# A change to a kernel

A Trainium2 kernel in raw Bass. Each change is traced through the code before it is run; then its result is given, and at the end why.

## The inputs

From the reference program:

~~~python
D_MODEL = 1024
BATCH = 1
SEQ = 256
DEPTH = 1
D_MIX = D_MODEL
D_CONV = D_MIX // 2
D_RET = D_MIX - D_CONV
N_RET_HEADS = 4
RET_HEAD_DIM = D_RET // N_RET_HEADS
CONV_WIDTH = 31
CHUNK = 128
D_FF = ((8 * D_MODEL // 3 + 255) // 256) * 256
D_PLE = 256
ROPE_BASE = 10000.0
EPS = 1e-6
D_IN = 2 * D_CONV + 4 * D_RET
DEPTH_2 = 2
GRID_W = 64
CTX_LEN = 256
N_MIXERS = 2
HEAD_DIM = 64
DA_HEADS = D_MODEL // (2 * HEAD_DIM)
NA_HEADS = D_MODEL // HEAD_DIM
NA_WIN_ROWS = 8
NA_WIN_COLS = 16
D_FF_2 = ((8 * D_MODEL + 3 * 256 - 1) // (3 * 256)) * 256
ROPE_THETA = 10000.0
Q_BLOCK = 128
_drawn_inputs = setup_inputs
def setup_inputs(seed=0):
    out = dict(first_inputs(seed))
    for name, value in second_inputs(seed + 1).items():
        if name != "x":
            out[name + "_2"] = value
    return out
def setup_inputs(seed=0):
    import zlib
    import numpy as np
    out = dict(_drawn_inputs(seed))
    spreads = {}
    factors = {'mix_pre_norm': 4.377,
     'conv_dw_b': 4.599,
     'conv_ln_w': 8.0,
     'conv_ln_b': 8.0,
     'mix_post_norm': 7.416,
     'ffn_pre_norm': 7.502,
     'ffn_post_norm': 8.0,
     'ple_post_norm': 8.0,
     'ada_b_2': 4.408,
     'norm_mix_2': 8.0,
     'norm_ffn_2': 5.067,
     'da_lambda_q1_2': 7.526,
     'da_lambda_k1_2': 8.0,
     'da_subln_2': 8.0,
     'na_rpb_2': 200.0,
     'norm_final_2': 23.274}
    for name, (base, spread) in spreads.items():
        noise = np.random.default_rng([zlib.crc32(name.encode()), seed]).standard_normal(out[name].shape)
        drawn = base * np.exp(spread * noise) if base else spread * noise
        out[name] = __import__('jax').numpy.asarray(drawn.astype(out[name].dtype))
    for name, factor in factors.items():
        out[name] = (out[name] * factor).astype(out[name].dtype)
    return out
~~~

## The kernel

This version passes the check below. Parts that the changes do not touch are left out, as marked.

~~~python
from contextlib import ExitStack
import numpy as np
import concourse.bass as bass
from concourse import mybir
F32 = mybir.dt.float32
F32R = mybir.dt.float32r
BF16 = mybir.dt.bfloat16
ALU = mybir.AluOpType
ACT = mybir.ActivationFunctionType
AX_X = mybir.AxisListType.X
P = 128
D = 1024
KT = D // P
SEQ = 256
NT = 2 * SEQ
FF = 2816
FT = FF // P
EPS = 1e-6
HALF = 4
SLOTS = 4
CONV_W = 31
CONV_T = 4
RET_H = 4
DA_H = 8
NA_H = 16
LAM_INIT = 0.2
NEG = -1.0e37
PHASES = [("in_u", 4), ("in_f", 6), ("in_v", 2), ("out", 4), ("pp", 1), ("gu", 22), ("dn", 12), ("pg", 4)]
for _l in range(2):
    PHASES += [(f"q{_l}", 4), (f"k{_l}", 4), (f"v{_l}", 4), (f"wo{_l}", 4), (f"gu{_l}", 22), (f"dn{_l}", 12)]
class Phase:
    def __init__(self, name, step0, steps, pair0):
        self.name, self.step0, self.steps, self.pair0 = name, step0, steps, pair0
        self.per_pair = 3 if name.startswith("dn") else 1
        self.body = 1 if name == "pp" else 2 * self.per_pair
        self.iters = steps // self.body
        self.pairs = 0 if name == "pp" else steps // self.per_pair
def plan():
    out, step, pair = {}, 0, 0
    for name, steps in PHASES:
        out[name] = ph = Phase(name, step, steps, pair)
        step += steps
        pair += ph.pairs
    return out, step
PH, STEPS = plan()
UNITS = 2 * STEPS
PP0 = 2 * PH["pp"].step0
PP_ROW = 2 * PH["pg"].step0 - 2
PP_BANKS = (0, 1, 0, 7)
RET_BANKS = (0, 1, 0, 1)
Q0, QP0 = 2 * PH["q0"].step0, PH["q0"].pair0
V1 = 2 * PH["v1"].step0
CHUNKS, CHUNK = 4, 6
WOVEN = CHUNK * (CHUNKS - 1)
ATT0 = 3 * DA_H
AHEAD = 4
def chunk_unit(n):
    j, m, half = n // CHUNK, n % CHUNK // 2, n % 2
    return Q0 + 8 * m + 2 * j + half
def set_of(w):
    return 1 if w >= WOVEN and w % 2 else 0
CTX_TILES = (range(0, 3), range(3, 6), range(6, KT))
XL_COUNT = {"m0": 6 * KT, "f0": 8 * KT, "m1": 10 * KT, "f1": 11 * KT}
SPREAD = ["pre1", "post1", "fpre1", "fpost1", "ple1", "m0", "f0", "m1", "f1", "final"]
SUMMED = {"post1": "out", "fpost1": "dn", "ple1": "pg", "f0": "wo0", "m1": "dn0", "f1": "wo1", "final": "dn1"}
NORMS = ["pre1", "c0", "post1", "fpre1", "fpost1", "ple1", "m0", "f0", "m1", "f1", "final"]
PCOLS = [("mix_pre", KT), ("mix_post", KT), ("ffn_pre", KT), ("ffn_post", KT), ("ple_post", KT), ("final", KT),
         ("n_mix", 2 * KT), ("n_ffn", 2 * KT), ("ada_b", 96), ("conv_w", CONV_T * CONV_W), ("conv_b", CONV_T),
         ("ln_w", CONV_T), ("ln_b", CONV_T), ("subln", 1), ("lam", 256)]
PAT = {}
_at = 0
for _n, _w in PCOLS:
    PAT[_n] = (_at, _w)
    _at += _w
NPAR = _at
ADA_UNITS = 6 * D // P
ADA_SLOTS = 4
GU_LOOP = 7
ADA_WOVEN = {"out": (1, 2, 0, 2), "gu": (1, 2, 2, 2 * GU_LOOP), "gx": (3, 4, 2 + 2 * GU_LOOP, 3 * (PH["gu"].iters - GU_LOOP))}
# ... lines 80 to 86 stand in the diff
    ADA_WOVEN[_n] = (_per, _slots, _at, _per * PH[_n].pairs)
    _at += _per * PH[_n].pairs
ADA_EARLY = ADA_WOVEN["gu0"][2]
assert _at == 2 * ADA_UNITS and ADA_EARLY == 5 * KT
def ada_row(a):
    return a + (0 if a < 2 * KT or a >= 5 * KT else KT if a < 4 * KT else -2 * KT)
def section(l, part):
    return KT * ([0, 1, 4, 2, 3, 5][part] if l == 0 else part)
def last_tenant(name, s):
    last = None
    for other, (_, slots, a0, units) in ADA_WOVEN.items():
        if other == name:
            return last
        if s < slots:
            last = max(a for a in range(a0, a0 + units) if (a - a0) % slots == s)
def slot_tenants(name, s):
    n = 0
    for other, (_, slots, _, units) in ADA_WOVEN.items():
        if other == name:
            return n
        n += units // slots if s < slots else 0
def build(nc, wall, wada, cond, xin, pin, par, tab, tab_ret, tab_rope, tab_mask, rpb, out):
    with ExitStack() as ctx:
        sems = {}
        def S(name):
            if name not in sems:
                sems[name] = ctx.enter_context(nc.semaphore(name))
            return sems[name]
        base = nc.sbuf_base
        base = (base + 31) // 32 * 32
        limit = nc.sbuf_usable_end
        arena_bytes = (limit - base) // 32 * 32
        ctx.enter_context(nc.sbuf_tensor("arena", [P, arena_bytes // 4], F32))
        cursor = [base]
        def at(name, shape, offset, dt=F32):
            size = 4 * int(np.prod(shape[1:]))
            assert offset + size <= base + arena_bytes, (name, offset + size - base - arena_bytes)
            return nc.alloc_sbuf_tensor_at(name, shape, dt, offset=offset)
        def sb(name, shape, dt=F32):
            o = cursor[0]
            cursor[0] = (o + 4 * int(np.prod(shape[1:])) + 31) // 32 * 32
            return at(name, shape, o, dt)
        class Region:
            def __init__(self, offset, size):
                self.o, self.end = offset, offset + size
            def take(self, name, shape, dt=F32):
                o = self.o
                self.o = (o + 4 * int(np.prod(shape[1:])) + 31) // 32 * 32
                assert self.o <= self.end, (name, self.o - self.end)
                return at(name, shape, o, dt)
        h = sb("h", [P, KT, NT])
        xs_at = cursor[0]
        xhl = sb("xhl", [P, 2, KT, NT], F32R)
        xh, xl = xhl[:, 0, :, :], xhl[:, 1, :, :]
        y = sb("y", [P, KT, NT])
        y_at = cursor[0] - 4 * KT * NT
        raw = sb("raw", [P, SLOTS, HALF, 256])
        wh = sb("wh", [P, SLOTS, HALF, 256], F32R)
        wl = sb("wl", [P, SLOTS, HALF, 256], F32R)
        rstd_at = cursor[0]
        rstd = sb("rstd", [P, SEQ])
        rcol = sb("rcol", [P, NT // P])
        ones = sb("ones", [P, P])
        ident = sb("ident", [P, P])
        mod = sb("mod", [P, 2, 48, 2])
        gsc = sb("gsc", [P, 2, 2, KT, 2])
        lam4 = sb("lam4", [P, 8])
        eps = sb("eps", [P, 1])
        idle = sb("idle", [P, 1])
        led = sb("led", [P, 2, 2])
        big_at = cursor[0]
        BIG = 4 * FT * NT * 2
        assert big_at + BIG <= base + arena_bytes, big_at + BIG - base - arena_bytes
        prm_at = (big_at + BIG + 31) // 32 * 32
        prm = at("prm", [P, NPAR], prm_at)
        sq = at("sq", [P, KT, NT], xs_at)
        fh = {SEQ: at("fh1", [P, FT, SEQ], big_at, F32R), NT: at("fh2", [P, FT, NT], big_at, F32R)}
# ... lines 164 to 172 stand in the diff
        r = Region(big_at, BIG)
        u = r.take("u", [P, 16, SEQ])
        vb = r.take("vb", [P, 2, 512])
        up = r.take("up", [P, CONV_T, CONV_W - 1 + SEQ])
        cy = r.take("cy", [P, CONV_T, SEQ])
        sw = r.take("sw", [P, 8, SEQ])
        st = r.take("st", [P, RET_H, 384])
        on = r.take("on", [P, 2, RET_H, P])
        dt_ = r.take("dt_", [P, RET_H, 384])
        rcs = r.take("rcs", [P, 2, SEQ])
        ssq = r.take("ssq", [P, 8])
        csb = at("csb", [P, 2, D], big_at + BIG - 8 * D)
        ada = at("ada", [P, ADA_SLOTS, D], big_at + BIG - 8 * D - 4 * D * ADA_SLOTS)
        ada_late = at("ada_late", [P, 2, D], y_at + 8 * D)
        spare = (prm_at + 4 * PAT["lam"][0] + 31) // 32 * 32
        unread = nc.alloc_sbuf_tensor_at("unread", [P, D], BF16, offset=spare)
        assert r.o <= big_at + BIG - 8 * D - 4 * D * ADA_SLOTS and spare + 2 * D <= base + arena_bytes
        mix = at("mix", [P, KT, SEQ], y_at)
        r = Region(big_at + 8 * FT * SEQ, BIG - 8 * FT * SEQ - 4 * D * (ADA_SLOTS + 2))
        ptf = r.take("ptf", [P, 2, SEQ])
        pth = r.take("pth", [P, 2, SEQ], F32R)
        ptl = r.take("ptl", [P, 2, SEQ], F32R)
        ppo = r.take("ppo", [P, KT, SEQ])
        r = Region(big_at, BIG)
        qkp = r.take("qk", [P, KT, 2, NT])
        qk = qkp[:].rearrange("p k m t -> p m k t")
        vv = r.take("vv", [P, 4, D])
        rope = r.take("rope", [P, 2, SEQ])
        qkl_at = r.o
        qkr = r.take("qkr", [P, 2, 2, NT])
        qkl = at("qkl", [P, 2, 2, NT], qkl_at, F32R)
        qkh = r.take("qkh", [P, 2, 2, NT], F32R)
        e2 = r.take("e2", [P, 2, 2, 512])
        pt = r.take("pt", [P, 2, 4, P])
        sm = r.take("sm", [P, 6, 16])
        osq = r.take("osq", [P, 2, P])
        ort = r.take("ort", [P, 4, DA_H])
        assert r.o <= big_at + BIG - 8 * D
        swh = at("sww", [P, KT, 2, SEQ], y_at)
        sww = swh[:].rearrange("p k m t -> p m k t")
        r = Region(big_at, BIG)
        q1 = r.take("q1", [P, KT, SEQ])
        k1 = r.take("k1", [P, KT, NT])
        v1 = r.take("v1", [P, 4, D])
        bias = r.take("bias", [P, 2, NA_H, SEQ])
        pt1 = r.take("pt1", [P, 2, 4, P])
        sm1 = at("sm1", [P, 4, 8], rstd_at)
        qks = r.take("qks", [P, 2, SEQ + NT], F32R)
        qksl = r.take("qksl", [P, 2, SEQ + NT], F32R)
        o1 = at("o1", [P, 2, D], y_at)
        e1 = at("e1", [P, 2, 2, 512], y_at + 8 * D)
        mask = at("mask", [P, SEQ], y_at + 12 * D)
        ps = ctx.enter_context(nc.psum_tensor("ps", [P, 8, 512], F32))
        landed = [S(f"landed{k}") for k in range(SLOTS)]
        hi_ready, lo_ready = S("hi_ready"), S("lo_ready")
        units_done = S("units_done")
        ada_landed = [S(f"ada_landed{k}") for k in range(ADA_SLOTS)]
        ada_used = S("ada_used")
        bank_free = S("bank_free")
        def sums(name):
            return rstd_ps if name == "c0" else sums_ps
        def pair_banks(j, n, wide=False):
            if n == SEQ and wide:
                return ps[:, 2 * j:2 * j + 2, 0:SEQ]
            if n == SEQ:
                return ps[:, j, :].rearrange("p (a b) -> p a b", a=2)
            return ps[:, 2 * j:2 * j + 2, :]
        def tile_bank(j, o, n, wide=False):
            return ps[:, j, o * SEQ:o * SEQ + SEQ] if n == SEQ and not wide else ps[:, 2 * j + o, 0:n]
        rope_ps = ps[:, 4, :].rearrange("p (a b) -> p a b", a=2)
        turned_ps = ps[:, 5, :].rearrange("p (a b) -> p a b", a=2)
        ret_ps = ps[:, 6:8, :]
        c0_acc = y[:, 4, SEQ:NT]
        sq_turned = at("sq_turned", [P, SEQ, KT], y_at)
        pre_acc = (y[:, 5, SEQ:NT], y[:, 6, SEQ:NT])
        def raw_tile(k):
            return ps[:, (2, 3, 5, 6)[k % HALF], 0:SEQ]
        def post_tile(k):
            return ps[:, 5 + k % 4 // 2, k % 2 * SEQ:k % 2 * SEQ + SEQ]
        def late_tile(k):
# ... lines 253 to 255 left out
        def led_before(l):
            return (KT + 1) * sum(f"gu{m}" in LED for m in range(l))
# ... lines 258 to 260 left out
        def ada_slot(name, s):
            return ada_late[:, s, :] if name in ("gu0", "dn0") else ada[:, s, :]
# ... lines 263 to 316 left out
        def _(sp):
# ... lines 318 to 334 left out
            def load_ada(name, i, s, moved=0):
# ... lines 336 to 340 left out
                if name == "gu0" and s == 0:
# ... lines 342 to 347 left out
            def stream(u0, u1, name=None):
# ... lines 349 to 357 left out
                def body(i, moved):
                    for s in range(n):
                        if name == "gu0" and isinstance(i, int):
# ... lines 361 to 364 left out
                        if name == "gu0" and isinstance(i, int):
                            turn = (((), (), (0, 1), (2, 3)), ((), (0, 1), (), (2, 3)))[i][s]
                        elif name == "gu0":
# ... lines 368 to 385 left out
                else:
                    if name == "gu0":
# ... lines 388 to 407 left out
            sp.dma_start(csb[:], bass.AP(cond.tensor, 0, [[0, P], [D, 2], [1, D]])).then_inc(S("cond_in"), 16)
# ... lines 409 to 426 left out
            for name in ("gu", "dn", "gu0", "dn0"):
                if name == "gu0":
# ... lines 429 to 558 left out
        def _(act):
# ... lines 560 to 587 left out
            def root(name, n, t0=0):
                act.wait_ge(S("sum_ready"), NORMS.index(name) + 1)
                nc.scalar.activation(rcol[:, t0 // P:n // P], sums(name)[:, t0 // P:n // P], ACT.Sqrt, scale=1.0 / D,
# ... lines 591 to 798 left out
            def gate_up(ph, n, f0):
                def first_led():
# ... lines 801 to 815 left out
                    if ph.name == "gu0":
                        condition_to(csb_late)
                def body(i, ahead=0, first=0):
                    for j in range(first, 2):
# ... lines 820 to 824 left out
                        if split:
# ... lines 826 to 828 left out
                            act.wait_ge(S(f"joined_{ph.name}"), i * 2 + (j + 1 - (ph.name in LED)))
# ... lines 830 to 836 left out
                if ph.name in LED:
                    first_led()
                    body(0, 2, 1)
                else:
                    if ph.name == "gu1":
                        second_step(ph)
                    if ph.name != "gu0":
# ... lines 844 to 872 left out
            for l in range(2):
# ... lines 874 to 985 left out
                led_ahead = f"gu{l}" in LED
# ... lines 987 to 989 left out
                if led_ahead:
                    u_ = 2 * (PH["gu1"].step0 + 2)
# ... lines 992 to 997 left out
                if l == 0 and not led_ahead:
                    for half in range(2):
# ... lines 1000 to 1002 left out
                        u_ = 2 * (PH["gu0"].step0 + 1) + half
# ... lines 1004 to 1007 left out
        def _(pe):
# ... lines 1009 to 1037 left out
            def features(ph, n, a=xh, b=xl, ktiles=KT, fresh=None, wide=False, within=None, first=0):
                led = ph.name in LED
# ... lines 1040 to 1331 left out
            for l in range(2):
# ... lines 1333 to 1503 left out
                if f"gu{l}" in LED:
# ... lines 1505 to 1513 left out
        def _(dve):
# ... lines 1515 to 1589 left out
            def condition(name, i, j, rows=None):
# ... lines 1591 to 1593 left out
                late = name in ("gu0", "dn0")
# ... lines 1595 to 1721 left out
            def gate_up(ph, n, f0):
                def first_led():
                    dve.wait_ge(S("f_lo"), f0 + 1)
                    dve.wait_ge(S("spread_kept"), 2 if n == SEQ and "gu0" in LED else 1)
                    for c in range(n // SEQ):
                        dve.wait_ge(S("led_bias"), (2 if n == SEQ and "gu0" in LED else 0) + c + 1)
# ... lines 1728 to 1741 left out
                def body(i, j0=0):
                    for j in range(j0, 2):
# ... lines 1744 to 1748 left out
                        if ph.name in JOINED:
                            dve.wait_ge(S(f"small_{ph.name}"), i * 2 + (j + 1 - (ph.name in LED)))
# ... lines 1751 to 1760 left out
                if ph.name in LED:
# ... lines 1762 to 1913 left out
            for l in range(2):
# ... lines 1915 to 2062 left out
                take_gated(PH[f"wo{l}"], n, l, 0, f"f{l}", f"gu{l}" in LED)
                recip(f"f{l}", n)
                modulate(l, 1, n, late_tile if l and "gu1" in LED else None)
# ... lines 2066 to 2079 left out
def gate_up_tiles(g, u):
    both = np.stack([g.reshape(D, FT, P), u.reshape(D, FT, P)], axis=2)
    return tiles_of(both.reshape(D, 2 * FF))
def down_tiles(w):
    padded = np.zeros((3 * 1024, D), w.dtype)
# ... lines 2085 to 2114 left out
def axial_order():
    one = np.concatenate([np.arange(0, 16), np.arange(32, 48), np.arange(16, 32), np.arange(48, 64)])
    return (np.arange(0, D, 64)[:, None] + one[None, :]).ravel()
def kernel(**inputs):
# ... lines 2119 to 2127 left out
    for l in range(2):
        qkv = g["da_wqkv_2" if l == 0 else "na_wqkv_2"][0]
        q, k, v = qkv[:, :D], qkv[:, D:2 * D], qkv[:, 2 * D:]
# ... lines 2131 to 2136 left out
    wada = g["ada_w_2"].transpose(0, 2, 1).reshape(2 * ADA_UNITS, P, D)
# ... lines 2138 to 2162 left out
    return np.ascontiguousarray(got.transpose(2, 1, 0).reshape(1, SEQ, D))
~~~

## The check

Each version is built for the chip and then run in the instruction-level simulator with its race detector on. The run must end, and the outputs must be finite and agree with the reference within bounds. A version can fail by a data race, a semaphore race, a deadlock, NaN or inf, wrong values, a read of memory that it has not written, or a refusal by the build. The simulator fills memory that was never written with NaN and refuses most reads of bytes that still belong to an earlier tile. The race detector takes semaphore waits and drains, with what follows from them, as order. Queue order serves between TensorE's matmuls and transposes, except in the row-tile case below; on another engine it does not order a compute instruction's write after an earlier compute instruction's read, whatever the distance. It also counts as data races, when nothing orders them, two engines on one PSUM bank and 32-partition quadrant, reads included; two matmuls from different row tiles of one tiling mode into one bank and quadrant; and two Pool instructions in which different Q7 cores both read or both write the same 16 partitions, the cores being counted from each operand's start partition. A wait on an engine's compute instruction covers its earlier compute instructions. Most reads of SBUF or PSUM bytes last written under another tensor's name are refused, padding included.

## Change 1, to the kernel above

~~~diff
--- before.py
+++ after.py
@@ -80,7 +80,7 @@
 OUT = (1, 3, 0, 2, 4, 5, 6, 7)
 GX_ROWS = ((0, 1), (2,))
 JOINED = ('gu1',)
-LED = ("gu1",)
+LED = ("gu0",)
 IN_U = (0, 1, 4, 5, 2, 3, 6, 7)
 _at = sum(ADA_WOVEN["gx"][2:])
 for _n, _per, _slots in (("dn", 3, 3), ("gu0", 2, 2), ("dn0", 3, 2)):
@@ -164,9 +164,9 @@
         fl = {SEQ: at("fl1", [P, FT, SEQ], big_at + 4 * FT * SEQ, F32R),
               NT: at("fl2", [P, FT, NT], big_at + 4 * FT * NT, F32R)}
         xu = {SEQ: at("xu1", [P, 2, KT, 1, SEQ + 2], big_at + 8 * FT * SEQ, F32R),
-              NT: at("xu2", [P, 2, KT, 2, SEQ + 2], big_at + BIG - 8 * KT * (NT + 4), F32R)}
+              NT: at("xu2", [P, 2, KT, 2, SEQ + 2], big_at + BIG - 8 * D - 8 * KT * (NT + 4), F32R)}
         spread = {SEQ: at("spread1", [P, SEQ], big_at + 8 * FT * SEQ + 8 * KT * (SEQ + 2)),
-                  NT: at("spread2", [P, NT], big_at + BIG - 8 * KT * (NT + 4) - 4 * NT)}
+                  NT: at("spread2", [P, NT], big_at + BIG - 8 * D - 8 * KT * (NT + 4) - 4 * NT)}
         sf = at("sf", [P, 2, 2, NT], y_at)
         sil = at("sil", [P, 2, NT], y_at)
         ft = at("ft", [P, 2, NT], y_at + 8 * NT)
~~~

### Trace

1. The hunks, in order.
   - `LED = ("gu0",)`: every `... in LED` test of `gu0` or `gu1` flips. Layer 0's gate/up phase now takes the led path at n = NT = 512, and layer 1's `gu1` leaves it. Touched are, among others, `xu[NT]`, `spread[NT]`, `led`, the semaphores `led_bias`, `spread_kept`, `f_lo`, `small_gu1` and `joined_gu1`, and the units prepared ahead of each phase.
   - `xu2` moves down by 8·D = 8192 bytes.
   - `spread2` moves down by the same 8192 bytes.

2. Are the moved buffers inside the arena, and clear of `csb`?
   - BIG = 4·22·512·2 = 90112, and `csb` holds 81920..90112 relative to `big_at`.
   - `xu2` is 64·516 = 33024 bytes, so it moves from 57088..90112 to 48896..81920.
   - `spread2` is 2048 bytes at 46848..48896.
   - Both fit and meet exactly at 48896 and 81920. The old place would have covered `csb`; the new one does not.

3. Does the attention region of layer 0 share those bytes?
   - `qk` ends at 32768, `vv` at 49152, `rope` at 51200, `qkl`/`qkr` at 59392, `qkh` at 67584, `e2` at 75776, `pt` at 79872, `sm` at 80256, `osq` at 81280 and `ort` at 81408.
   - `xu2` therefore covers the last 256 bytes of `vv` and everything after it; `spread2` lies in `vv`.
   - `xu2` serves the gate/up product, which follows `wo0`. The writes of `xu2` are left out, so their exact order after the attention reads stays unproved.

4. Does `fl2` collide with the spread row? `fl2` tile f starts at 45056 + 2048·f.
   - Tile 0 is 45056..47104 and overlaps `spread2[0:64]` with its columns 448..511.
   - Tile 1 is 47104..49152 and overlaps `spread2[64:512]` and the first 256 bytes of `xu2`.
   - At the old offset the spread row lay in tiles 4 and 5. Now tile 0's low part may be written near the spread reads of `first_led`. On VectorE, queue order does not order a write after an earlier read in this check.
   - The accesses in lines 1728 to 1741 are left out, so this is a possible race only.

5. Do the counts that mention LED follow the change?
   - In VectorE's `first_led` at n = 512, `"spread_kept"` is awaited at 1 and `led_bias` at c + 1, hence 1 and 2 for the two chunks. The offset of 2 applies only to n == SEQ, which no longer runs the led path.
   - `joined_gu1` and `small_gu1` are awaited at `i * 2 + (j + 1 - (ph.name in LED))`. For `gu1` that is now 1, 2, 3 and so on, up to 22 at i = 10, j = 1. Previously body(0) began at j = 1 with a wait for 1. Both ends use the same expression.
   - `led_before(1)` becomes KT + 1 = 9 and `led_before(0)` stays 0. These adapt.

6. Do ScalarE's conditioning and stepping follow?
   - `gate_up` contains `if ph.name == "gu0": condition_to(csb_late)`, and the led branch runs `first_led()` and `body(0, 2, 1)`. For `gu1` the other branch now runs `second_step(ph)`.
   - Both forms exist.

7. What does ScalarE prepare ahead of the led phase? The step starts by hand:
   - four input phases 4 + 6 + 2 + 4 = 16, `pp` to 17, `gu` to 39, `dn` to 51, `pg` to 55;
   - `q0`, `k0`, `v0`, `wo0` to 71, so `gu0` starts at 71;
   - `gu0` to 93, `dn0` to 105, the four layer-1 projections to 121, so `gu1` starts at 121.

8. In ScalarE's layer loop, `led_ahead = f"gu{l}" in LED` is now True at l = 0 and False at l = 1. The block under it begins `u_ = 2 * (PH["gu1"].step0 + 2)`, with the phase name fixed. In the passing version it ran only at l = 1, where 2·123 = 246 was right. Now it runs at l = 0, where the unit two steps into the led phase is 2·73 = 146. The value is 100 units, or 50 steps, too far.

9. Can a unit of 246 be harmless there? The sibling `if l == 0 and not led_ahead:` sets `u_ = 2 * (PH["gu0"].step0 + 1) + half`, so `u_` names a weight unit handled ahead of the phase. The uses in lines 992 to 997 are left out.
   - `raw`, `wh` and `wl` have SLOTS·HALF = 16 tiles of 256 columns, so only a few steps are resident. Step 123 cannot be landed while step 73 is being prepared, since its loads need slots released by steps in between.
   - A wait on a landing or a unit count derived from 246 therefore cannot be met: TensorE needs ScalarE's split of the `gu0` weights, and SyncE needs the freed slots.
   - If only the slot were derived, step 123 gives 123 mod 4 = 3 and step 73 gives 1, so the wrong slot would be split.

10. Correction to step 6: the branches adapt inside `gate_up`, but the lookahead before it does not, and no printed line overrides `u_` by layer. At l = 1 the block is skipped, and `second_step` covers `gu1`.

11. Weighing. The fixed `PH["gu1"]` in a block now entered at layer 0 is met on every schedule, before `gu0`'s body. The most likely result is ScalarE waiting for a unit 50 steps ahead while the stream waits for ScalarE. The overlap of `spread2` with `fl2` tiles 0 and 1 is a possible race, met later. Because the consuming lines are unseen, some chance of a race or of a pass remains. The forecast is a deadlock.

Verdict before the run: it deadlocks (chance of passing: 17 in 100).

### Result

The version passed the check. It also gave the right result on a Trainium2 chip.

## Why change 1 passed

A near version read memory that it had not written, or went out of bounds:

~~~text
RuntimeError: Attempt to read data for sbuf tensor csb_88 (id: 46) accessed memory that's potentially conflicting with
  - xu2_72 (line 124, 
~~~

From that version to this one:

~~~diff
--- before.py
+++ after.py
@@ -165,7 +165,7 @@
               NT: at("fl2", [P, FT, NT], big_at + 4 * FT * NT, F32R)}
         xu = {SEQ: at("xu1", [P, 2, KT, 1, SEQ + 2], big_at + 8 * FT * SEQ, F32R),
-              NT: at("xu2", [P, 2, KT, 2, SEQ + 2], big_at + BIG - 8 * KT * (NT + 4), F32R)}
+              NT: at("xu2", [P, 2, KT, 2, SEQ + 2], big_at + BIG - 8 * D - 8 * KT * (NT + 4), F32R)}
         spread = {SEQ: at("spread1", [P, SEQ], big_at + 8 * FT * SEQ + 8 * KT * (SEQ + 2)),
-                  NT: at("spread2", [P, NT], big_at + BIG - 8 * KT * (NT + 4) - 4 * NT)}
+                  NT: at("spread2", [P, NT], big_at + BIG - 8 * D - 8 * KT * (NT + 4) - 4 * NT)}
         sf = at("sf", [P, 2, 2, NT], y_at)
         sil = at("sil", [P, 2, NT], y_at)
~~~

`LED = ("gu0",)` sends layer 0's 512-column gate/up through the led path, which uses `xu2`. The easiest break is `csb`: its 8·D = 8192 bytes lie at 81920..90112 from `big_at`.

With the near version's `big_at + BIG - 8 * KT * (NT + 4)`, the 33024-byte `xu2` fills 57088..90112 and covers all of `csb`. Its message names that pair: a read of `csb_88` in memory held by `xu2_72`. So conditioning input was still read after `xu2` had been written. The reader is likely part of the late conditioning in `gu0`, where `condition_to(csb_late)` stands; neither its body nor `csb_late` is printed, and the message does not print the instruction.

The extra `- 8 * D` puts `xu2` at 48896..81920, ending where `csb` begins, and `spread2` at 46848..48896. The new range also covers `ada` (65536..81920), but `ada_slot` gives `gu0` and `dn0` `ada_late`, which lies in `y`.

The rule, that most reads of bytes belonging to another tensor's name are refused, comes from the check and the message. The passing kernel before the change was protected because only `gu1`, at 256 columns, was led, so `NT`'s buffers were not used by that path. The chip ran this version correctly; the near version on a chip: not run.

The trace in hindsight. Step 8's arithmetic (246 against 146) is right, but steps 9 to 11 turned it into a deadlock without a printed wait that uses `u_`. Step 9 also used the wrong index: it took step 123 mod 4 = 3 and step 73 mod 4 = 1. `UNITS = 2 * STEPS`, `HALF = 4` against `KT` = 8, and the `half` in `chunk_unit` show that a slot holds one unit, half a step. Then 246 mod 4 and 146 mod 4 are both 2, the same slot. The four slots hold two steps. The run shows that the fixed name does no harm.

Step 2 found the real hazard, that the old place would cover `csb`, but did not ask who still reads `csb` in `gu0`, and the last step ignored it. Step 3 omitted `ada`. Step 4's overlap sums are right, yet the suspected race is in the passing version's layout and the detector reported none.

To carry over. When a phase switch brings a large overlay buffer into use earlier, list every tensor in its byte range that is still read in that phase. When a fixed unit number looks stale, find the wait that uses it before forecasting a deadlock.
